# FFN block: weight sums split from the seven-product step and prepared early, output rows started ahead in the other PSUM pool with pinned matmul order

A Trainium2 kernel in Tile, reviewed for correctness before it was run.

## The reference

~~~python
import math
import jax, jax.numpy as jnp
from jax import lax
import numpy as np
D_MODEL = 1024
BATCH = 1
SEQ = 512
DEPTH = 2
DA_HEADS = 4
DA_QK_DIM = 64
DA_V_DIM = 2 * DA_QK_DIM
RET_HEADS = 4
RET_QK_DIM = 64
RET_V_DIM = 64
RET_CHUNK = 128
SC_WIDTH = 256
SC_GROUPS = 4
CONV_W = 3
D_FF = 2816
REL_BUCKETS = 32
REL_MAX_DIST = 128
ROPE_THETA = 10000.0
Q_BLOCK = 128
EPS = 1e-6
N_BRANCH = 3
DA_QK_W = DA_HEADS * 2 * DA_QK_DIM
DA_V_W = DA_HEADS * DA_V_DIM
RET_QK_W = RET_HEADS * RET_QK_DIM
RET_V_W = RET_HEADS * RET_V_DIM
IN_SPLITS = (DA_QK_W, DA_QK_W, DA_V_W,
             RET_QK_W, RET_QK_W, RET_V_W, RET_V_W,
             SC_WIDTH, SC_WIDTH, SC_WIDTH,
             N_BRANCH * D_MODEL)
IN_WIDTH = 2 * DA_QK_W + DA_V_W + 2 * RET_QK_W + 2 * RET_V_W + 3 * SC_WIDTH + N_BRANCH * D_MODEL
kernel_name = "hybrid_gated_diffattn_retention_shortconv"
def rmsnorm(x, g):
    xf = x.astype(jnp.float32)
    y = xf * lax.rsqrt(jnp.mean(xf * xf, axis=-1, keepdims=True) + EPS)
    return (y * g.astype(jnp.float32)).astype(x.dtype)
def causal_dwconv(x, w, b):
    S = x.shape[1]
    K = w.shape[0]
    xp = jnp.pad(x, ((0, 0), (K - 1, 0), (0, 0)))
    y = b + xp[:, 0:S] * w[0]
    for k in range(1, K):
        y = y + xp[:, k:k + S] * w[k]
    return y
def rel_bucket(n):
    max_exact = REL_BUCKETS // 2
    nf = jnp.maximum(n, 1).astype(jnp.float32)
    large = max_exact + (jnp.log(nf / max_exact) / math.log(REL_MAX_DIST / max_exact)
                         * (REL_BUCKETS - max_exact)).astype(jnp.int32)
    large = jnp.minimum(large, REL_BUCKETS - 1)
    return jnp.where(n < max_exact, n, large)
def rotary(x, pos):
    d = x.shape[-1]
    half = d // 2
    inv = ROPE_THETA ** (-jnp.arange(half, dtype=jnp.float32) / half)
    ang = pos.astype(jnp.float32)[:, None] * inv[None, :]
    cos = jnp.cos(ang)[None, :, None, :]
    sin = jnp.sin(ang)[None, :, None, :]
    xf = x.astype(jnp.float32)
    x1, x2 = xf[..., :half], xf[..., half:]
    return jnp.concatenate([x1 * cos - x2 * sin, x2 * cos + x1 * sin], axis=-1)
def diff_attention(q, k, v, lam, bias_dist):
    B, S, H = q.shape[0], q.shape[1], q.shape[2]
    qh = jnp.transpose(q, (0, 2, 3, 1, 4)).astype(jnp.float32)
    kh = jnp.transpose(k, (0, 2, 3, 1, 4)).astype(jnp.float32)
    vh = jnp.transpose(v, (0, 2, 1, 3)).astype(jnp.float32)
    kpos = jnp.arange(S)
    neg = jnp.finfo(jnp.float32).min
    def block(i):
        start = i * Q_BLOCK
        qb = lax.dynamic_slice_in_dim(qh, start, Q_BLOCK, axis=3)
        dist = (start + jnp.arange(Q_BLOCK))[:, None] - kpos[None, :]
        bias = jnp.transpose(bias_dist[jnp.maximum(dist, 0)], (2, 0, 1)).astype(jnp.float32)
        s = jnp.einsum('bhmqd,bhmkd->bhmqk', qb, kh) + bias[None, :, None]
        s = jnp.where(dist >= 0, s, neg)
        p = jax.nn.softmax(s, axis=-1)
        a = p[:, :, 0] - lam * p[:, :, 1]
        return jnp.einsum('bhqk,bhke->bhqe', a, vh)
    out = lax.map(block, jnp.arange(S // Q_BLOCK))
    return jnp.transpose(out, (1, 0, 3, 2, 4)).reshape(B, S, H, -1)
def retention(q, k, v):
    B, S, H, dk = q.shape
    dv = v.shape[-1]
    C = RET_CHUNK
    N = S // C
    lg = jnp.log(1.0 - 2.0 ** (-5.0 - jnp.arange(H, dtype=jnp.float32)))
    to_chunks = lambda t: jnp.transpose(t.astype(jnp.float32).reshape(B, N, C, H, t.shape[-1]), (0, 3, 1, 2, 4))
    qc, kc, vc = to_chunks(q), to_chunks(k), to_chunks(v)
    idx = jnp.arange(C, dtype=jnp.float32)
    diff = idx[:, None] - idx[None, :]
    d_intra = jnp.where(diff[None] >= 0, jnp.exp(lg[:, None, None] * jnp.maximum(diff, 0.0)[None]), 0.0)
    inner = jnp.einsum('bhncd,bhnjd->bhncj', qc, kc) * d_intra[None, :, None]
    inner = jnp.einsum('bhncj,bhnje->bhnce', inner, vc)
    k_dec = kc * jnp.exp(lg[:, None] * (C - 1 - idx)[None])[None, :, None, :, None]
    kv = jnp.einsum('bhncd,bhnce->nbhde', k_dec, vc)
    chunk_decay = jnp.exp(lg * C)[None, :, None, None]
    def step(R, kv_n):
        return R * chunk_decay + kv_n, R
    _, R_prev = lax.scan(step, jnp.zeros((B, H, dk, dv), jnp.float32), kv)
    q_dec = qc * jnp.exp(lg[:, None] * (idx + 1.0)[None])[None, :, None, :, None]
    cross = jnp.einsum('bhncd,nbhde->bhnce', q_dec, R_prev)
    o = inner + cross
    return jnp.transpose(o, (0, 2, 3, 1, 4)).reshape(B, S, H, dv)
def setup_inputs(seed: int = 0) -> dict:
    key = jax.random.key(seed)
    ks = jax.random.split(key, 24)
    f32 = jnp.float32
    nrm = lambda k, shape, s: jax.random.normal(k, shape, f32) * s
    gain = lambda k, shape: 1.0 + 0.05 * jax.random.normal(k, shape, f32)
    return {
        "x": nrm(ks[0], (BATCH, SEQ, D_MODEL), 1.0),
        "rel_bias": nrm(ks[1], (REL_BUCKETS, DA_HEADS), 0.5),
        "norm_mix_g": gain(ks[2], (DEPTH, D_MODEL)),
        "w_in": nrm(ks[3], (DEPTH, D_MODEL, IN_WIDTH), D_MODEL ** -0.5),
        "b_gate": nrm(ks[4], (DEPTH, N_BRANCH * D_MODEL), 0.02),
        "da_q_norm_g": gain(ks[5], (DEPTH, DA_QK_DIM)),
        "da_k_norm_g": gain(ks[6], (DEPTH, DA_QK_DIM)),
        "da_lambda": nrm(ks[7], (DEPTH, 4, DA_QK_DIM), 0.1),
        "da_subln_g": gain(ks[8], (DEPTH, DA_V_DIM)),
        "ret_norm_g": gain(ks[9], (DEPTH, RET_V_DIM)),
        "sc_conv_w": nrm(ks[10], (DEPTH, CONV_W, SC_WIDTH), CONV_W ** -0.5),
        "sc_conv_b": nrm(ks[11], (DEPTH, SC_WIDTH), 0.02),
        "w_branch_da": nrm(ks[12], (DEPTH, DA_V_W, D_MODEL), DA_V_W ** -0.5),
        "w_branch_ret": nrm(ks[13], (DEPTH, RET_V_W, D_MODEL), RET_V_W ** -0.5),
        "w_branch_sc": nrm(ks[14], (DEPTH, SC_WIDTH, D_MODEL), SC_WIDTH ** -0.5),
        "w_out": nrm(ks[15], (DEPTH, D_MODEL, D_MODEL), 0.5 * D_MODEL ** -0.5),
        "norm_ffn_g": gain(ks[16], (DEPTH, D_MODEL)),
        "w_ffn_in": nrm(ks[17], (DEPTH, D_MODEL, 2 * D_FF), D_MODEL ** -0.5),
        "ffn_conv_w": nrm(ks[18], (DEPTH, CONV_W, D_FF), CONV_W ** -0.5),
        "ffn_conv_b": nrm(ks[19], (DEPTH, D_FF), 0.02),
        "w_ffn_out": nrm(ks[20], (DEPTH, D_FF, D_MODEL), 0.5 * D_FF ** -0.5),
    }
def reference(x, rel_bias, norm_mix_g, w_in, b_gate, da_q_norm_g, da_k_norm_g, da_lambda,
              da_subln_g, ret_norm_g, sc_conv_w, sc_conv_b, w_branch_da, w_branch_ret,
              w_branch_sc, w_out, norm_ffn_g, w_ffn_in, ffn_conv_w, ffn_conv_b, w_ffn_out):
    B, S, D = x.shape
    pos = jnp.arange(S)
    bias_dist = rel_bias[rel_bucket(pos)]
    offs = np.cumsum(IN_SPLITS)[:-1].tolist()
    for l in range(DEPTH):
        h = rmsnorm(x, norm_mix_g[l])
        proj = jnp.einsum('bsd,de->bse', h, w_in[l])
        (da_q, da_k, da_v, r_q, r_k, r_v, r_g,
         sc_b, sc_c, sc_x, gate_pre) = jnp.split(proj, offs, axis=-1)
        lam_init = 0.8 - 0.6 * math.exp(-0.3 * l)
        lp = da_lambda[l].astype(jnp.float32)
        lam = jnp.exp(jnp.sum(lp[0] * lp[1])) - jnp.exp(jnp.sum(lp[2] * lp[3])) + lam_init
        q = rmsnorm(da_q.reshape(B, S, DA_HEADS, 2, DA_QK_DIM), da_q_norm_g[l]) * (DA_QK_DIM ** -0.5)
        k = rmsnorm(da_k.reshape(B, S, DA_HEADS, 2, DA_QK_DIM), da_k_norm_g[l])
        v = da_v.reshape(B, S, DA_HEADS, DA_V_DIM)
        o_da = diff_attention(q, k, v, lam, bias_dist)
        o_da = (rmsnorm(o_da, da_subln_g[l]) * (1.0 - lam_init)).astype(x.dtype).reshape(B, S, DA_V_W)
        rq = rotary(r_q.reshape(B, S, RET_HEADS, RET_QK_DIM), pos)
        rk = rotary(r_k.reshape(B, S, RET_HEADS, RET_QK_DIM), pos) * (RET_QK_DIM ** -0.5)
        rv = r_v.reshape(B, S, RET_HEADS, RET_V_DIM)
        o_ret = rmsnorm(retention(rq, rk, rv), ret_norm_g[l]).reshape(B, S, RET_V_W)
        o_ret = (o_ret * jax.nn.silu(r_g.astype(jnp.float32))).astype(x.dtype)
        o_sc = sc_b * causal_dwconv(sc_c * sc_x, sc_conv_w[l], sc_conv_b[l])
        gates = jax.nn.sigmoid((gate_pre + b_gate[l]).astype(jnp.float32)).astype(x.dtype)
        gates = gates.reshape(B, S, N_BRANCH, D)
        y = (gates[:, :, 0] * jnp.einsum('bse,ed->bsd', o_da, w_branch_da[l])
             + gates[:, :, 1] * jnp.einsum('bse,ed->bsd', o_ret, w_branch_ret[l])
             + gates[:, :, 2] * jnp.einsum('bse,ed->bsd', o_sc, w_branch_sc[l]))
        x = x + jnp.einsum('bsd,de->bse', y, w_out[l])
        h = rmsnorm(x, norm_ffn_g[l])
        gu = jnp.einsum('bsd,df->bsf', h, w_ffn_in[l])
        g_ff, u_ff = gu[..., :D_FF], gu[..., D_FF:]
        g_ff = causal_dwconv(g_ff, ffn_conv_w[l], ffn_conv_b[l])
        x = x + jnp.einsum('bsf,fd->bsd', jax.nn.silu(g_ff) * u_ff, w_ffn_out[l])
    return x
_drawn_inputs = setup_inputs
def setup_inputs(seed=0):
    import zlib
    import numpy as np
    out = dict(_drawn_inputs(seed))
    spreads = {}
    factors = {'b_gate': 8.0,
     'da_q_norm_g': 3.538,
     'da_k_norm_g': 3.935,
     'da_subln_g': 3.94,
     'ret_norm_g': 4.405,
     'sc_conv_b': 7.136,
     'ffn_conv_b': 7.273}
    for name, (base, spread) in spreads.items():
        noise = np.random.default_rng([zlib.crc32(name.encode()), seed]).standard_normal(out[name].shape)
        drawn = base * np.exp(spread * noise) if base else spread * noise
        out[name] = __import__('jax').numpy.asarray(drawn.astype(out[name].dtype))
    for name, factor in factors.items():
        out[name] = (out[name] * factor).astype(out[name].dtype)
    return out
~~~

## The kernel before

This version passed the check below.

~~~python
import math
from contextlib import ExitStack
import numpy as np
import concourse.bass as bass
import concourse.tile as tile
from concourse import mybir
from concourse.masks import make_identity
from concourse._compat import with_exitstack
F32 = mybir.dt.float32
F32R = mybir.dt.float32r
I32 = mybir.dt.int32
AF = mybir.ActivationFunctionType
ALU = mybir.AluOpType
AX = mybir.AxisListType
PSUM = bass.MemoryType.PSUM
DRAM = bass.MemoryType.DRAM
P = 128
D = 1024
S = 512
DEPTH = 2
KT = D // P
ST = S // P
H = 4
DFF = 2816
FT = DFF // P
GROUPS = (5, 9, 8)
HALF = S // 2
BUCKETS = 32
MAX_DIST = 128
EPS = 1e-6
BIG = 1.0e30
NTU = 30
STATS = 2
WARM = 11
SINGLE = 1
FILL = 80
SOME = 5
COVER = 3.9
DONE = object()
HL = 3
NN = 9
G_MIX, G_FFN, B_GATE, G_Q, G_K, G_SUB, G_RET = 0, 8, 16, 40, 41, 42, 43
SC_W, SC_B, FF_W, FF_B, NPAR = 44, 50, 52, 118, 140
@with_exitstack
def trunk(ctx, tc, xT, wr, wh, wt, wda, wret, wsc, wo, wf, w2, par, lamp, relb, onehot, mask, rope, gtab, out):
    nc = tc.nc
    V, A, G, T = nc.vector, nc.scalar, nc.gpsimd, nc.tensor
    cp = ctx.enter_context(tc.tile_pool(name="cp", bufs=1))
    wp = ctx.enter_context(tc.tile_pool(name="wp", bufs=3))
    tp = ctx.enter_context(tc.tile_pool(name="tp", bufs=1))
    sp = ctx.enter_context(tc.tile_pool(name="sp", bufs=4))
    ctx.enter_context(tc.tile_pool(name="edge", bufs=1, side="right")).tile([P, 8], F32, name="edge")
    phase = [None]
    pm = ctx.enter_context(tc.tile_pool(name="pm", bufs=4, space=PSUM))
    pa = ctx.enter_context(tc.tile_pool(name="pa", bufs=4, space=PSUM))
    dr = ctx.enter_context(tc.tile_pool(name="dr", bufs=1, space=DRAM))
    def temp(name, w=S):
        return tp.tile([P, w], F32, tag="s", name=name, bufs=6, padded_shape=[P, S])
    def gslot(name):
        return phase[0].tile([P, S], F32, tag="g", name=name, bufs=9)
    def pairN(name):
        return tp.tile([P, 2, S], F32R, tag="N", name=name, bufs=NN)
    def pairA(name, w=S):
        return phase[0].tile([P, 2, w], F32R, tag="aT", name=name, bufs=2, padded_shape=[P, 2, S])
    def slotX(name):
        return tp.tile([P, 2, S], F32R, tag="x", name=name, bufs=KT)
    def wide(name, dt=F32R):
        return tp.tile([P, ST, 256], dt, tag="N", name=name, bufs=NN)
    def run(steps):
        for _ in steps:
            pass
    def weave(first, second):
        due = 0.0
        for _ in first:
            due += COVER
            while due > 0.0:
                cost = next(second, None)
                if cost is None:
                    break
                due -= cost
        run(second)
    def staggered(tasks):
        t = 0
        while tasks:
            live = []
            for start, task in tasks:
                if start <= t and next(task, DONE) is DONE:
                    continue
                live.append((start, task))
            tasks = live
            t += 1
            yield
    def small(n, name):
        return sp.tile([P, n], F32, tag=f"s{n}", name=name, bufs=8)
    def main(name):
        return pm.tile([P, S], F32, tag="main", name=name)
    def aux(name):
        return pa.tile([P, S], F32, tag="aux", name=name)
    starting = [True]
    def ordered(i):
        if starting[0]:
            tc.keep_in_program_order(i)
        return i
    def load_w(src, name):
        n = int(np.prod(src.shape[1:]))
        with tc.high_priority():
            raw = wp.tile([P, n], F32, tag="raw", bufs=4, name="raw_" + name, padded_shape=[P, D])
            ordered(nc.sync.dma_start(raw if len(src.shape) == 2 else raw.rearrange("p (b n) -> p b n", b=src.shape[1]), src))
        return raw
    def split_w(raw, name):
        n = int(np.prod(raw.shape[1:]))
        with tc.high_priority():
            tag, bufs = ("", HL) if 2 * n > D else ("b", 2)
            hi, lo = [
                wp.tile([P, n], F32R, tag=t + tag, name=f"{t}_{name}", padded_shape=[P, D if n > D // 2 else D // 2], bufs=bufs)
                for t in ("hi", "lo")
            ]
            flat = len(raw.shape) == 2
            h, w = [t if flat else t.rearrange("p (b n) -> p b n", b=raw.shape[1]) for t in (hi, lo)]
            A.copy(h, raw)
            V.tensor_tensor(w, raw, h.bitcast(F32), ALU.subtract)
        return hi, lo
    def weights(src, name):
        return split_w(load_w(src, name), name)
    def mm3(o, a, b, start, stop, more=False):
        T.matmul(o, a[0], b[0], start=start, stop=False, skip_group_check=more)
        T.matmul(o, a[0], b[1], start=False, stop=False, skip_group_check=more)
        T.matmul(o, a[1], b[0], start=False, stop=stop, skip_group_check=more)
    def split(src, hi, lo, g=None):
        if g is None:
            A.copy(hi, src)
            V.tensor_tensor(lo, src, hi.bitcast(F32), ALU.subtract)
        else:
            A.activation(hi, src, AF.Copy, scale=g)
            V.scalar_tensor_tensor(lo, src, g, hi.bitcast(F32), ALU.mult, ALU.subtract)
        return hi, lo
    def split2(src, t, g=None):
        n = src.shape[-1]
        return split(src, t[:, 0, :n], t[:, 1, :n], g)
    ident = cp.tile([P, P], F32, name="ident")
    ones = cp.tile([P, P], F32, name="ones")
    cp.tile([P, FILL], F32, name="fill")
    x = [cp.tile([P, S], F32, name=f"x{k}") for k in range(KT)]
    mask_t = cp.tile([P, P], F32, name="mask_t")
    make_identity(nc, ident)
    G.memset(ones, 1.0)
    warm = cp.tile([P, 32], F32, name="warm")
    A.activation(warm[:, 0:1], ones[:, 0:1], AF.Tanh)
    ps = pa.tile([P, S], F32, tag="aux", name="ps_warm")
    for _ in range(WARM):
        T.matmul(ps[:, :P], ones, ones, start=True, stop=True)
    pars = [cp.tile([P, NPAR], F32, name=f"par{l}") for l in range(DEPTH)]
    with tc.high_priority():
        ordered(nc.sync.dma_start(pars[0], par[0]))
    def load_x(k):
        with tc.high_priority():
            ordered(nc.sync.dma_start(x[k], xT[:, k]))
    gtab_t = cp.tile([P, ST, 8], F32, name="gtab_t")
    def constants():
        for l in range(1, DEPTH):
            nc.sync.dma_start(pars[l], par[l])
        nc.sync.dma_start(gtab_t, gtab)
        nc.sync.dma_start(mask_t, mask)
    line = dr.tile([H, 640], F32, name="line")
    def biases():
        rb = cp.tile([BUCKETS + 1, 16], F32, name="rb")[:, :H]
        V.memset(rb[BUCKETS : BUCKETS + 1], -BIG)
        G.dma_start(rb[:BUCKETS], relb)
        for a, b in ((0, 512), (512, 640)):
            oh = temp(f"oh{a}", b - a)[: BUCKETS + 1]
            G.dma_start(oh, onehot[:, a:b])
            ps = aux(f"psb{a}")
            T.matmul(ps[:H, : b - a], rb, oh, start=True, stop=True)
            row = temp(f"line{a}", b - a)[:H]
            V.tensor_copy(row, ps[:H, : b - a])
            G.dma_start(line[:, a:b], row)
    pads = [cp.tile([P, S + 2], F32, name=f"pad{i}") for i in range(2)]
    for t in pads:
        G.memset(t[:, 0:2], 0.0)
    def rsqrt(f, v, n, name):
        t = sp.tile([P, n], F32, tag=f"nt{n}", name=f"nt{name}", bufs=2)
        V.tensor_scalar(t.bitcast(I32), v.bitcast(I32), 1, None, ALU.logical_shift_right)
        V.tensor_scalar(f.bitcast(I32), t.bitcast(I32), -1.0, float(0x5F3759DF), ALU.mult, ALU.add)
        for _ in range(3):
            V.scalar_tensor_tensor(t, f, -0.5, f, ALU.mult, ALU.mult)
            V.tensor_tensor(t, t, v, ALU.mult)
            V.scalar_tensor_tensor(f, t, 1.5, f, ALU.add, ALU.mult)
    def split_x(l, which, name, k):
        return split2(x[k], slotX(f"xs{k}{name}"), pars[l][:, which + k : which + k + 1])
    def norm_x(name):
        *_, last = norm_steps(name)
        return last
    pinned, turned, late = [False], [None], ExitStack()
    def begin(i):
        if pinned[0]:
            tc.keep_in_program_order(i)
        return i
    def norm_steps(name):
        ss = temp(f"ss{name}")
        A.activation(ss, x[0], AF.Square)
        for k in range(1, KT):
            sq = temp(f"sq{k}{name}")
            A.activation(sq, x[k], AF.Square)
            V.tensor_tensor(ss, ss, sq, ALU.add)
        ps = aux(f"pss{name}")
        for st in range(ST):
            i = T.matmul(ps[:, st : st + 1], ss[:, st * P : (st + 1) * P], ones[:, 0:1], start=True, stop=True)
            if not st:
                begin(i)
        yield i
        ms = small(4, f"ms{name}")
        V.tensor_scalar(ms, ps[:, 0:4], 1.0 / D, EPS, ALU.mult, ALU.add)
        r = sp.tile([P, 4], F32, tag="r", name=f"r{name}", bufs=2)
        rsqrt(r, ms, 4, name)
        pr = transposes(lambda st: r[:, st : st + 1].broadcast_to([P, P]), f"pr{name}")
        rB = sp.tile([P, S], F32, tag="rB", name=f"rB{name}", bufs=1)
        A.copy(rB, pr)
        yield r, rB
    def project(xg, ps, w, at=None, between=None):
        for k, xk in enumerate(xg):
            if k == at:
                pinned[0] = True
                late.enter_context(tc.issue_after(between().ins))
                pinned[0] = False
            sl = slice(k * P, (k + 1) * P)
            mm3(ps, (w[0][:, sl], w[1][:, sl]), xk, k == 0, k == len(xg) - 1)
    def rms_cols(sq, n, scale, name):
        ms = small(n, f"ms{name}")
        V.tensor_reduce(ms, sq, AX.X, ALU.add)
        V.tensor_scalar(ms, ms, scale, EPS, ALU.mult, ALU.add)
        f = small(n, f"f{name}")
        rsqrt(f, ms, n, name)
        return f
    def transposes(src, name):
        ps = aux(name)
        for st in range(ST):
            i = T.transpose(ps[:, st * P : (st + 1) * P], src(st), ident)
            if not st:
                begin(i)
        turned[0] = i
        return ps
    def conv(dst, padt, wcol, bcol):
        A.activation(dst, padt[:, 2 : S + 2], AF.Identity, bias=bcol, scale=wcol(2))
        V.scalar_tensor_tensor(dst, padt[:, 1 : S + 1], wcol(1), dst, ALU.mult, ALU.add)
        V.scalar_tensor_tensor(dst, padt[:, 0:S], wcol(0), dst, ALU.mult, ALU.add)
    def layer(l):
        with tc.tile_pool(name=f"mix{l}", bufs=1, reuse_waits="tile", side="right") as mp:
            phase[0] = mp
            mix(l, mp)
        with tc.tile_pool(name=f"ffn{l}", bufs=1, reuse_waits="tile", side="right") as fp:
            ffn(l, fp)
    def mix(l, mp):
        pt = pars[l]
        L = f"L{l}"
        klz = mp.tile([P, 2, S], F32R, name=f"klz{L}")
        state = mp.tile([P, 2, ST - 1, P], F32R, name=f"state{L}")
        qz = [mp.tile([P, ST, 2, P], F32R, name=f"qz{a}{L}") for a in range(2)]
        rope_t = mp.tile([P, 2, ST, 64], F32, name=f"rope{L}")
        bias_t = mp.tile([P, H, S], F32, name=f"bias{L}")
        G.memset(state.bitcast(F32), 0.0)
        G.memset(klz.bitcast(F32), 0.0)
        for t in qz:
            G.memset(t.bitcast(F32), 0.0)
        def back(h, n):
            at = bias_t[:, h, n - 1 : n]
            return bass.AP(at.tensor, at.offset, [at.ap[0], (-1, n)])
        def tables():
            at = line[:, 0:1]
            G.dma_start(bias_t, bass.AP(at.tensor, at.offset, [[1, P], [640, H], [1, S]]))
        lam_init = 0.8 - 0.6 * math.exp(-0.3 * l)
        xg = []
        if l:
            xg = [split_x(l, G_MIX, f"m{L}", k) for k in range(KT)]
        def natural(src, w, name, evacuate):
            ps = [main(f"pn{name}{st}")[:, :w] for st in range(ST)]
            for u in range(4):
                for ks in (((2 * u,), (2 * u + 1,)) if u < SINGLE and len(xg) < KT else ((2 * u, 2 * u + 1),)):
                    new = range(len(xg), max(len(xg), KT if ks[-1] == 5 else ks[-1] + 1))
                    for k in new:
                        load_x(k)
                    cols = slice((ks[0] % 2) * w, (ks[-1] % 2 + 1) * w)
                    raw = load_w(src[u, :, cols], f"n{name}{ks[0]}")
                    with tc.high_priority():
                        for k in new:
                            xg.append(split_x(l, G_MIX, f"m{L}", k))
                    hi, lo = split_w(raw, f"n{name}{ks[0]}")
                    if len(xg) == KT:
                        starting[0] = False
                    for st in range(ST):
                        cols = slice(st * P, (st + 1) * P)
                        for j, k in enumerate(ks):
                            sl = slice(j * w, (j + 1) * w)
                            mm3(
                                ps[st],
                                (xg[k][0][:, cols], xg[k][1][:, cols]),
                                (hi[:, sl], lo[:, sl]),
                                k == 0,
                                k == KT - 1,
                            )
                        if ks[-1] == KT - 1:
                            evacuate(st, ps[st])
                yield w / 100.0
        rr = []
        g8 = lambda t: t.rearrange("p (g d) -> p g d", d=64)
        def evacuate_rqk(st, ps):
            pre = temp(f"pre{st}{L}")
            V.tensor_tensor(g8(pre), g8(ps), rret[:, st].unsqueeze(2).broadcast_to([P, 8, 64]), ALU.mult)
            t = gslot(f"rr{st}{L}")
            tb = temp(f"tb{st}{L}")
            cs = rope_t[:, 0, st].unsqueeze(1).broadcast_to([P, 8, 64])
            sn = rope_t[:, 1, st].unsqueeze(1).broadcast_to([P, 8, 64])
            V.tensor_tensor(g8(t), g8(pre), cs, ALU.mult)
            V.tensor_tensor(g8(tb)[:, :, 0:32], g8(pre)[:, :, 32:64], sn[:, :, 0:32], ALU.mult)
            V.tensor_tensor(g8(tb)[:, :, 32:64], g8(pre)[:, :, 0:32], sn[:, :, 32:64], ALU.mult)
            V.tensor_tensor(t, t, tb, ALU.add)
            rr.append(t)
        first = natural(wr[l, 0], S, f"rqk{L}", evacuate_rqk)
        for _ in range(STATS):
            next(first)
        if not l:
            for _ in range(3 - STATS):
                next(first)
            constants()
        nc.sync.dma_start(rope_t, rope)
        r, rB = norm_x(f"m{L}")
        r2 = small(4, f"r2{L}")
        V.tensor_tensor(r2, r, r, ALU.mult)
        V.tensor_scalar(r2, r2, 1.0 / 64, None, ALU.mult)
        rh = small(4, f"rh{L}")
        V.tensor_scalar(rh, r, 0.5, None, ALU.mult)
        rqk = sp.tile([P, ST, 2, 2], F32, tag="rqk", name=f"rqk{L}", bufs=2)
        rb_ = r.unsqueeze(2).broadcast_to([P, ST, 2])
        V.tensor_scalar(rqk[:, :, 0], rb_, -0.125, None, ALU.mult)
        V.tensor_scalar(rqk[:, :, 1], rb_, 1.0, None, ALU.mult)
        rret = sp.tile([P, ST, 8], F32, tag="rret", name=f"rret{L}", bufs=2)
        V.tensor_tensor(rret, gtab_t, r.unsqueeze(2).broadcast_to([P, ST, 8]), ALU.mult)
        run(first)
        if not l:
            biases()
        tables()
        lpt = temp(f"lam{L}", 256).rearrange("p (a d) -> p a d", d=64)
        G.dma_start(lpt, lamp[l].partition_broadcast(P))
        lp = temp(f"lp{L}", 128).rearrange("p (a d) -> p a d", a=2)
        V.tensor_tensor(lp, lpt[:, 0::2], lpt[:, 1::2], ALU.mult)
        ls = small(2, f"ls{L}")
        V.tensor_reduce(ls, lp, AX.X, ALU.add)
        A.activation(ls, ls, AF.Exp)
        nlam = sp.tile([P, 1], F32, tag="nlam", name=f"nlam{L}", bufs=2)
        V.tensor_tensor(nlam, ls[:, 1:2], ls[:, 0:1], ALU.subtract)
        V.tensor_scalar(nlam, nlam, -lam_init, None, ALU.add)
        rv = [pairN(f"rv{b}{L}").rearrange("p a (s e) -> p a s e", s=2) for b in range(2)]
        sg = wide(f"sg{L}", F32)
        def evacuate_rvg(st, ps):
            A.activation(sg[:, st], ps[:, 256:512], AF.Tanh, scale=rh[:, st : st + 1])
            split(ps[:, 0:256], rv[st // 2][:, 0, st % 2], rv[st // 2][:, 1, st % 2], r[:, st : st + 1])
            V.scalar_tensor_tensor(sg[:, st], sg[:, st], 1.0, ps[:, 256:512], ALU.add, ALU.mult)
        run(natural(wr[l, 1], S, f"rvg{L}", evacuate_rvg))
        qkv = [None] * H
        def head_chunk(h):
            nat = wide(f"nat{h}{L}", F32)
            v = pairN(f"v{h}{L}")
            ms = small(16, f"msqk{h}{L}")
            def evacuate(st, ps):
                sl = slice(st * P, (st + 1) * P)
                A.copy(nat[:, st], ps[:, 0:256])
                A.activation(ps[:, 0:256], ps[:, 0:256], AF.Square)
                split(ps[:, 256:384], v[:, 0, sl], v[:, 1, sl], r[:, st : st + 1])
                V.tensor_reduce(ms[:, 4 * st : 4 * st + 4], g8(ps[:, 0:256]), AX.X, ALU.add)
            qkv[h] = nat, v
            yield from natural(wh[l, h], 384, f"h{h}{L}", evacuate)
            m4 = ms.rearrange("p (s g) -> p s g", g=4)
            V.tensor_tensor(m4, m4, r2.unsqueeze(2).broadcast_to([P, ST, 4]), ALU.mult)
            V.tensor_scalar(ms, ms, EPS, None, ALU.add)
            f = small(16, f"fqk{h}{L}")
            rsqrt(f, ms, 16, f"qk{h}{L}")
            yield 0.5
            V.tensor_tensor(f, f, rqk.rearrange("p s a b -> p (s a b)"), ALU.mult)
            n4 = nat.rearrange("p s (g d) -> p (s g) d", d=64)
            V.tensor_tensor(n4, n4, f.unsqueeze(2).broadcast_to([P, 16, 64]), ALU.mult)
        om = [None] * KT
        def attention(h):
            while not ready[h]:
                next(rest)
            nat, v = qkv[h]
            halves = slice(0, 64), slice(64, P)
            gq, gk = pt[:, G_Q : G_Q + 1], pt[:, G_K : G_K + 1]
            qs2, kh2 = pairN(f"q{h}{L}"), pairN(f"k{h}{L}")
            ps = transposes(lambda st: nat[:, st, 0:P], f"pt0{h}{L}")
            for m in range(2):
                a, b = halves[m], halves[1 - m]
                A.activation(qs2[a, m], ps[a], AF.Copy, scale=gq[a])
                V.scalar_tensor_tensor(qs2[b, m], ps[a], gq[a], qs2[a, m].bitcast(F32), ALU.mult, ALU.subtract)
            ps = transposes(lambda st: nat[:, st, P : 2 * P], f"pt1{h}{L}")
            for m in range(2):
                a, b = halves[m], halves[1 - m]
                A.activation(kh2[a, m], ps[a], AF.Copy, scale=gk[a])
                A.activation(kh2[b, m], ps[a], AF.Copy, scale=gk[a])
                V.scalar_tensor_tensor(klz[a, m], ps[a], gk[a], kh2[a, m].bitcast(F32), ALU.mult, ALU.subtract)
            yield
            yield
            o = mp.tile([P, S], F32, tag="o", name=f"o{h}{L}", bufs=2)
            zs = sp.tile([P, 4], F32, tag="zs", name=f"zs{h}{L}", bufs=2)
            ms = sp.tile([P, 4], F32, tag="mso", name=f"mso{h}{L}", bufs=2)
            st_ = [{} for _ in range(ST)]
            def scores(i):
                W = (i + 1) * P
                nm = f"{h}{i}{L}"
                qs = slice(i * P, (i + 1) * P)
                z = small(2, f"z{nm}")
                e = []
                pS2 = [aux(f"pS{m}{nm}") for m in range(2)]
                for m in range(2):
                    T.matmul(pS2[m][:, :W], qs2[:, m, qs], kh2[:, m, :W], start=True, stop=False)
                    T.matmul(pS2[m][:, :W], qs2[:, m, qs], klz[:, m, :W], start=False, stop=True)
                for m, pS in enumerate(pS2):
                    s_ = temp(f"s{m}{nm}", W)
                    mn = small(1, f"mn{m}{nm}")
                    V.tensor_tensor_reduce(s_, pS[:, :W], back(h, W), 1.0, 3.0e38, ALU.add, ALU.min, mn)
                    A.activation(s_, s_, AF.Exp, bias=mn, scale=-1.0, accum_out=z[:, m : m + 1])
                    e.append(s_)
                st_[i].update(z=z, e=e)
            def combine(i):
                z, e = st_[i]["z"], st_[i]["e"]
                c = small(2, f"c{h}{i}{L}")
                V.reciprocal(c, z)
                V.tensor_copy(zs[:, i : i + 1], c[:, 0:1])
                V.scalar_tensor_tensor(c[:, 1:2], c[:, 1:2], nlam, z[:, 0:1], ALU.mult, ALU.mult)
                V.scalar_tensor_tensor(e[0], e[1], c[:, 1:2], e[0], ALU.mult, ALU.add)
            def turn(i):
                W = (i + 1) * P
                e = st_[i]["e"]
                pT = aux(f"pT{h}{i}{L}")
                for J in range(i + 1):
                    T.transpose(pT[:, J * P : (J + 1) * P], e[0][:, J * P : (J + 1) * P], ident)
                st_[i]["a"] = split2(pT[:, :W], pairA(f"aT{h}{i}{L}"))
            def values(i):
                if i % 2 == 0:
                    st_[0]["po"] = aux(f"po{i}{h}{L}").rearrange("p (i a e) -> p i a e", i=2, a=2)
                oi = st_[0]["po"][:, i % 2]
                ah, al = st_[i]["a"]
                qs = slice(i * P, (i + 1) * P)
                for J in range(i + 1):
                    js = slice(J * P, (J + 1) * P)
                    T.matmul(oi, ah[:, js], v[:, :, js], start=J == 0, stop=False)
                    T.matmul(oi[:, 0], al[:, js], v[:, 0, js], start=False, stop=J == i)
                A.copy(o[:, qs], oi[:, 0])
                V.tensor_tensor(o[:, qs], o[:, qs], oi[:, 1], ALU.add)
                A.activation(oi[:, 0], o[:, qs], AF.Square, scale=zs[:, i : i + 1], accum_out=ms[:, i : i + 1])
            for t in range(ST + 1):
                if t < ST:
                    scores(t)
                if t:
                    turn(t - 1)
                yield
                if t < ST:
                    combine(t)
                if t:
                    values(t - 1)
                yield
            V.tensor_scalar(ms, ms, 1.0 / P, EPS, ALU.mult, ALU.add)
            f = small(4, f"fo{h}{L}")
            rsqrt(f, ms, 4, f"o{h}{L}")
            V.scalar_tensor_tensor(f, f, 1.0 - lam_init, zs, ALU.mult, ALU.mult)
            V.tensor_tensor(
                o.rearrange("p (g d) -> p g d", d=P),
                o.rearrange("p (g d) -> p g d", d=P),
                f.unsqueeze(2).broadcast_to([P, 4, P]),
                ALU.mult,
            )
            yield
            yield
            ps = transposes(lambda st: o[:, st * P : (st + 1) * P], f"pto{h}{L}")
            om[h] = split2(ps, pairN(f"om{h}{L}"), pt[:, G_SUB : G_SUB + 1])
            yield
        kn = (wide(f"knh{L}"), wide(f"knl{L}"))
        def retention(p):
            if p == 0:
                for st in range(ST):
                    split(rr[st][:, 256:512], kn[0][:, st], kn[1][:, st])
            rT = []
            for c in (p, 2 + p):
                ps = transposes(lambda st: rr[st][:, c * P : (c + 1) * P], f"ptr{c}{L}")
                rT.append(split2(ps, pairN(f"rT{c}{L}")))
            rq, rk = rT
            for hh in range(2):
                b = slice(hh * 64, (hh + 1) * 64)
                A.copy(qz[0][b, :, hh], rq[0][b].bitcast(F32).rearrange("p (n i) -> p n i", n=ST))
                V.tensor_copy(qz[1][b, :, hh], rq[1][b].bitcast(F32).rearrange("p (n i) -> p n i", n=ST))
            yield
            yield
            es = slice(p * P, (p + 1) * P)
            pR = [aux(f"pR{b}{p}{L}").rearrange("p (n a e) -> p n a e", n=2, a=2) for b in range(2)]
            R = temp(f"R{p}{L}", 3 * P)
            R3 = R.rearrange("p (n e) -> p n e", e=P)
            for m in range(ST - 1):
                Rm, v2 = pR[m // 2][:, m % 2], rv[m // 2][:, :, m % 2, es]
                T.matmul(Rm, kn[0][:, m, es], v2, start=True, stop=False)
                T.matmul(Rm[:, 0], kn[1][:, m, es], v2[:, 0], start=False, stop=True)
            for b, ms in enumerate((slice(0, 2), slice(2, 3))):
                A.copy(R3[:, ms], pR[b][:, : ms.stop - ms.start, 0])
                V.tensor_tensor(R3[:, ms], R3[:, ms], pR[b][:, : ms.stop - ms.start, 1], ALU.add)
            V.tensor_tensor(R[:, P : 2 * P], R[:, P : 2 * P], R[:, 0:P], ALU.add)
            V.tensor_tensor(R[:, 2 * P : 3 * P], R[:, 2 * P : 3 * P], R[:, P : 2 * P], ALU.add)
            for hh in range(2):
                b = slice(hh * 64, (hh + 1) * 64)
                split(R3[b, :, b], state[b, 0, :, b], state[b, 1, :, b])
            o = temp(f"onr{p}{L}")
            ov = o.rearrange("p (n h d) -> p n h d", n=ST, h=2)
            PT = [None, None]
            def scores(b):
                pS = aux(f"pS{p}{b}{L}")
                for n in (2 * b, 2 * b + 1):
                    ns = slice(n * P, (n + 1) * P)
                    mm3(pS[:, n % 2 * 256 : n % 2 * 256 + 256], (rk[0][:, ns], rk[1][:, ns]), (qz[0][:, n], qz[1][:, n]), True, True)
                d_ = temp(f"rd{p}{b}{L}")
                V.tensor_tensor(
                    d_.rearrange("p (n i) -> p n i", n=ST),
                    pS.rearrange("p (n i) -> p n i", n=ST),
                    mask_t.unsqueeze(1).broadcast_to([P, ST, P]),
                    ALU.mult,
                )
                PT[b] = split2(d_, pairA(f"PT{p}{b}{L}"))
            def values(b):
                po = aux(f"por{p}{b}{L}").rearrange("p (n h a e) -> p n h a e", n=2, h=2, a=2)
                for n in (2 * b, 2 * b + 1):
                    ns = slice(n * P, (n + 1) * P)
                    on = po[:, n % 2]
                    for hh in range(2):
                        hs = slice((2 * p + hh) * 64, (2 * p + hh + 1) * 64)
                        cols = slice((n % 2 * 2 + hh) * P, (n % 2 * 2 + hh + 1) * P)
                        T.matmul(on[:, hh], PT[b][0][:, cols], rv[b][:, :, n % 2, hs], start=hh == 0, stop=False)
                        T.matmul(on[:, hh, 0], PT[b][1][:, cols], rv[b][:, 0, n % 2, hs], start=False, stop=n == 0 and hh == 1)
                    if n:
                        mm3(on[:, :, 0], (rq[0][:, ns], rq[1][:, ns]), (state[:, 0, n - 1], state[:, 1, n - 1]), False, True)
                oh = ov[:, 2 * b : 2 * b + 2]
                A.copy(oh, po[:, :, :, 0])
                V.tensor_tensor(oh, oh, po[:, :, :, 1], ALU.add)
            scores(0)
            yield
            scores(1)
            yield
            values(0)
            yield
            values(1)
            o8 = o.rearrange("p (g d) -> p g d", d=64)
            sq = temp(f"sqr{p}{L}")
            sqv = sq.rearrange("p (g d) -> p g d", d=64)
            A.activation(sqv, o8, AF.Square)
            f = rms_cols(sqv, 8, 1.0 / 64, f"r{p}{L}")
            yield
            fv = f.rearrange("p (n a) -> p n a", a=2)
            V.tensor_tensor(fv, fv, rh.unsqueeze(2).broadcast_to([P, ST, 2]), ALU.mult)
            V.tensor_tensor(o8, o8, f.unsqueeze(2).broadcast_to([P, 8, 64]), ALU.mult)
            onv = o.rearrange("p (n e) -> p n e", n=ST)
            V.tensor_tensor(onv, onv, sg[:, :, es], ALU.mult)
            yield
            yield
            ps = transposes(lambda st: o[:, st * P : (st + 1) * P], f"ptor{p}{L}")
            om[4 + p] = split2(ps, mp.tile([P, 2, S], F32R, name=f"omr{p}{L}"), pt[:, G_RET : G_RET + 1])
            yield
        def proj_T(u, name):
            w = weights(wt[l, u], f"t{L}{u}")
            ps = main(f"pt{name}")
            project(xg, ps, w)
            return ps
        def shortconv(j):
            ev = []
            for b in (1, 2, 0):
                if ev:
                    yield 5.2
                e = gslot(f"sc{b}{j}{L}")
                V.tensor_tensor(e, proj_T(2 * b + j, f"sc{b}{j}{L}"), rB, ALU.mult)
                ev.append(e)
            padt = pads[j]
            V.tensor_tensor(padt[:, 2 : S + 2], ev[0], ev[1], ALU.mult)
            y = gslot(f"scy{j}{L}")
            wc = SC_W + 3 * j
            conv(y, padt, lambda t: pt[:, wc + t : wc + t + 1], pt[:, SC_B + j : SC_B + j + 1])
            V.tensor_tensor(y, y, ev[2], ALU.mult)
            om[6 + j] = split2(y, pairN(f"oms{j}{L}"))
            yield 5.2
        bh = sp.tile([P, 24], F32, tag="bh", name=f"bh{L}", bufs=1)
        V.tensor_scalar(bh, pt[:, B_GATE : B_GATE + 24], 0.5, None, ALU.mult)
        def gate(b, d):
            j = b * KT + d
            t = gslot(f"gt{j}{L}")
            V.tensor_tensor(t, proj_T(6 + j, f"g{j}{L}"), rB, ALU.mult)
            A.activation(t, t, AF.Tanh, bias=bh[:, j : j + 1], scale=0.5)
            return t
        def branch(t, d, b, w, ks, mats):
            ps = main(f"pb{d}{b}{L}")
            for n, k in enumerate(ks):
                sl = slice(k * P, (k + 1) * P)
                mm3(ps, (w[0][:, sl], w[1][:, sl]), mats[n], n == 0, n == len(ks) - 1)
            V.scalar_tensor_tensor(t, t, 1.0, ps, ALU.add, ALU.mult)
        acc = [None] * KT
        def side(b, src, mats):
            for d in range(KT):
                t = gate(b, d)
                yield 5.2
                if d % 2 == 0:
                    w = weights(src[l, d // 2], f"b{b}{L}{d}")
                branch(t, d, b, w, range(2 * (d % 2), 2 * (d % 2) + 2), mats())
                if acc[d] is None:
                    acc[d] = t
                else:
                    V.tensor_tensor(acc[d], acc[d], t, ALU.add)
                yield 1.3
        ready = [False] * H
        def filler():
            side2 = side(2, wsc, lambda: om[6:8])
            def some(n):
                for _ in range(n):
                    yield next(side2)
            between = (shortconv(0), shortconv(1), some(SOME))
            for h in range(H):
                yield from head_chunk(h)
                ready[h] = True
                if h < H - 1:
                    yield from between[h]
            yield from side2
            yield from side(1, wret, lambda: om[4:6])
        rest = filler()
        weave(staggered([(4 * p, retention(p)) for p in range(2)] + [(6 + 8 * h, attention(h)) for h in range(H)]), rest)
        y = []
        for d in range(KT):
            t = gate(0, d)
            branch(t, d, 0, weights(wda[l, d], f"bd{L}{d}"), range(4), om[0:4])
            V.tensor_tensor(t, acc[d], t, ALU.add)
            y.append(split2(t, pairN(f"y{d}{L}")))
        for e in range(KT):
            w = weights(wo[l, e], f"o{L}{e}")
            ps = main(f"po{e}{L}")
            project(y, ps, w)
            V.scalar_tensor_tensor(x[e], ps, 0.5, x[e], ALU.mult, ALU.add)
    def ffn(l, fp):
        pt = pars[l]
        L = f"L{l}"
        xg = [split_x(l, G_FFN, f"f{L}", k) for k in range(KT)]
        steps = norm_steps(f"f{L}")
        norm = []
        def rooted():
            with tc.high_priority():
                norm.append(next(steps)[1])
            return turned[0]
        def summed():
            with tc.high_priority():
                return next(steps)
        X = [fp.tile([P, 2, 7, HALF], F32R, name=f"X{k}{L}") for k in range(KT // 2)]
        def sums4(name):
            return fp.tile([P, 4, HALF], F32, tag="sum", name=name, bufs=2)
        def halves(k):
            n = []
            for j in (k, k + KT // 2):
                t = temp(f"xn{j}{L}")
                V.scalar_tensor_tensor(t, x[j], pt[:, G_FFN + j : G_FFN + j + 1], norm[0], ALU.mult, ALU.mult)
                n.append(t)
            b11, b12, b21, b22 = n[0][:, :HALF], n[0][:, HALF:], n[1][:, :HALF], n[1][:, HALF:]
            t = sums4(f"xt{k}{L}")
            V.tensor_tensor(t[:, 0], b11, b12, ALU.subtract)
            V.scalar_tensor_tensor(t[:, 1], t[:, 0], -1.0, b22, ALU.mult, ALU.subtract)
            V.tensor_tensor(t[:, 2], b22, b12, ALU.subtract)
            V.scalar_tensor_tensor(t[:, 3], t[:, 1], -1.0, b21, ALU.mult, ALU.subtract)
            flat = lambda a: a.rearrange("p a s -> p (a s)")
            split(b11, X[k][:, 0, 0], X[k][:, 1, 0])
            split(n[1], flat(X[k][:, 0, 1:3]), flat(X[k][:, 1, 1:3]))
            split(flat(t), flat(X[k][:, 0, 3:7]), flat(X[k][:, 1, 3:7]))
        def plain(f):
            both = wf[l, f].rearrange("p (b n) -> p b n", n=S)
            ps = main(f"pg{f}{L}")
            project(xg, ps, split_w(load_w(both[:, 1::2], f"fg{L}{f}"), f"fg{L}{f}"), *(() if f else (6, summed)))
            pu = main(f"pu{f}{L}")
            wu = split_w(load_w(both[:, 0::2], f"fu{L}{f}"), f"fu{L}{f}")
            if not f:
                project(xg, pu, wu, 5, rooted)
            padt = pads[f % 2]
            V.tensor_tensor(padt[:, 2 : S + 2], ps, norm[0], ALU.mult)
            c = temp(f"c{f}{L}")
            wc = FF_W + 3 * f
            conv(c, padt, lambda t: pt[:, wc + t : wc + t + 1], pt[:, FF_B + f : FF_B + f + 1])
            A.activation(c, c, AF.Silu)
            if f:
                project(xg, pu, wu)
            u = temp(f"u{f}{L}")
            V.tensor_tensor(u, pu, norm[0], ALU.mult)
            V.tensor_tensor(u, u, c, ALU.mult)
            return split2(u, pairN(f"act{f}{L}"))
        def seven(f):
            upper, lower = [load_w(wf[l, f, :, b * D : (b + 1) * D], f"f{b}{L}{f}") for b in range(2)]
            a21, a11, a22, a12 = upper[:, :S], upper[:, S:], lower[:, :S], lower[:, S:]
            with tc.high_priority():
                w11 = split_w(a11, f"fa{L}{f}")
                s31 = fp.tile([P, 2, S], F32, tag="sum", name=f"s31{f}{L}", bufs=2)
                V.tensor_tensor(s31[:, 0], a21, a11, ALU.add)
                V.tensor_tensor(s31[:, 1], a21, a22, ALU.add)
                h31, l31 = slotX(f"h31{f}{L}"), slotX(f"l31{f}{L}")
                split(s31, h31, l31)
                s24 = fp.tile([P, 2, S], F32, tag="sum", name=f"s24{f}{L}", bufs=2)
                V.tensor_tensor(s24[:, 0], s31[:, 1], a11, ALU.add)
                V.tensor_tensor(s24[:, 1], s24[:, 0], a12, ALU.add)
                h24, l24 = slotX(f"h24{f}{L}"), slotX(f"l24{f}{L}")
                split(s24, h24, l24)
                w2212 = split_w(lower, f"fb{L}{f}")
            w22, w12 = [tuple(t[:, b * S : (b + 1) * S] for t in w2212) for b in range(2)]
            def product(o, w, b, start, stop):
                for k in range(KT // 2):
                    sl = slice(k * P, (k + 1) * P)
                    mm3(o, (w[0][:, sl], w[1][:, sl]), (X[k][:, 0, b], X[k][:, 1, b]), start and k == 0, stop and k == KT // 2 - 1, True)
            a = main(f"pa{f}{L}")[:, :HALF]
            b = main(f"pb{f}{L}")
            padt = pads[f % 2]
            u = temp(f"u{f}{L}")
            product(a, w11, 0, True, True)
            A.copy(padt[:, 2 : HALF + 2], a)
            product(b[:, HALF:], (h31[:, 1], l31[:, 1]), 3, True, True)
            A.copy(u[:, HALF:], b[:, HALF:])
            product(a, (h24[:, 0], l24[:, 0]), 4, False, True)
            A.copy(padt[:, HALF + 2 : S + 2], a)
            product(b[:, HALF:], (h24[:, 1], l24[:, 1]), 2, False, True)
            product(a, (h31[:, 0], l31[:, 0]), 5, False, True)
            V.tensor_tensor(u[:, HALF:], u[:, HALF:], a, ALU.add)
            product(b[:, :HALF], w12, 1, False, True)
            V.tensor_tensor(padt[:, 2 : S + 2], padt[:, 2 : S + 2], b, ALU.add)
            product(a, w22, 6, False, True)
            A.copy(u[:, :HALF], a)
            c = temp(f"c{f}{L}")
            wc = FF_W + 3 * f
            conv(c, padt, lambda t: pt[:, wc + t : wc + t + 1], pt[:, FF_B + f : FF_B + f + 1])
            A.activation(c, c, AF.Silu)
            V.tensor_tensor(u, u, c, ALU.mult)
            return split2(u, pairN(f"act{f}{L}"))
        def rows(grp, f0, act, d):
            ps = main(f"p2{grp}{d}{L}")
            width = len(act)
            edge = min(width, KT // 2) if width > KT else 0
            for a, b in ((0, edge), (edge, width)):
                if a < b:
                    w = weights(w2[l, d, :, (f0 + a) * P : (f0 + b) * P], f"w2{L}{grp}{d}{a}")
                    for n in range(a, b):
                        sl = slice((n - a) * P, (n - a + 1) * P)
                        mm3(ps, (w[0][:, sl], w[1][:, sl]), act[n], n == 0, n == width - 1)
            V.scalar_tensor_tensor(x[d], ps, -1.0 if grp else 1.0, x[d], ALU.mult, ALU.add)
            if l == DEPTH - 1 and grp == len(GROUPS) - 1:
                nc.sync.dma_start(out[:, d], x[d])
        f0 = 0
        todo = list(range(KT // 2))
        for grp, width in enumerate(GROUPS):
            act = []
            for f in range(f0, f0 + width):
                act.append(seven(f) if grp else plain(f))
                if f == 1:
                    late.close()
                if grp == 0 and f and todo:
                    halves(todo.pop(0))
            for d in range(KT):
                rows(grp, f0, act, d)
            f0 += width
    for l in range(DEPTH):
        layer(l)
def _consts():
    f = np.float32
    onehot = np.zeros((BUCKETS + 1, 640), f)
    half = BUCKETS // 2
    for n in range(640):
        dist = n - 127
        if dist < 0:
            onehot[BUCKETS, n] = -1.0
            continue
        b = dist
        if dist >= half:
            b = half + int(math.log(dist / half) / math.log(MAX_DIST / half) * (BUCKETS - half))
            b = min(b, BUCKETS - 1)
        onehot[b, n] = -1.0
    inv = (f(10000.0) ** (-np.arange(32, dtype=f) / f(32))).astype(f)
    ang = (np.arange(S, dtype=f)[:, None] * inv[None, :]).astype(f).astype(np.float64)
    cs, sn = np.cos(ang), np.sin(ang)
    table = np.stack([np.concatenate([cs, cs], 1), np.concatenate([-sn, sn], 1)], 0).astype(f)
    rope = np.ascontiguousarray(table.reshape(2, ST, P, 64).transpose(2, 0, 1, 3))
    mask = (np.arange(P)[None, :] >= np.arange(P)[:, None]).astype(f)
    pos = np.arange(S, dtype=np.float64)
    gtab = np.zeros((P, ST, 4, 2), f)
    for c in range(4):
        for b in range(2):
            g = np.float64(np.log1p(-(2.0 ** (-5.0 - (2 * (c % 2) + b)))))
            col = np.exp(g * pos) if c < 2 else np.exp(-g * pos) / 8.0
            gtab[:, :, c, b] = col.reshape(ST, P).T
    return onehot, mask, rope, gtab.reshape(P, ST, 8)
def _layout(i):
    C = np.ascontiguousarray
    def cols(w, n):
        L, kk, _ = w.shape
        return C(w.reshape(L, kk // P, P, n, P).transpose(0, 3, 2, 1, 4)).reshape(L, n, P, kk)
    w_in = i["w_in"]
    nat = np.concatenate([w_in[:, :, o + h * P : o + (h + 1) * P] for h in range(H) for o in (0, 512, 1024)], 2)
    def rows(w, n, width):
        return C(w.reshape(DEPTH, 4, 2, P, n, width).transpose(0, 4, 1, 3, 2, 5)).reshape(DEPTH, n, 4, P, 2 * width)
    def two(w):
        return C(cols(w, KT).reshape(DEPTH, 4, 2, P, 256).transpose(0, 1, 3, 2, 4)).reshape(DEPTH, 4, P, 512)
    a = {}
    a["xT"] = C(i["x"][0].T.reshape(KT, P, S).transpose(1, 0, 2))
    a["wr"] = rows(w_in[:, :, 1536:2560], 2, S)
    a["wh"] = rows(nat, H, 384)
    a["wt"] = cols(w_in[:, :, 2560:], NTU)
    a["wda"] = cols(i["w_branch_da"], KT)
    a["wret"] = two(i["w_branch_ret"])
    a["wsc"] = two(i["w_branch_sc"])
    a["wo"] = cols(i["w_out"], KT)
    wf = i["w_ffn_in"].reshape(DEPTH, 2, KT // 2, P, 2, FT, P)[:, :, :, :, ::-1].transpose(0, 5, 3, 1, 4, 2, 6)
    a["wf"] = C(wf).reshape(DEPTH, FT, P, 2 * KT * P)
    a["w2"] = cols(i["w_ffn_out"], KT)
    par = np.zeros((DEPTH, P, NPAR), np.float32)
    par[:, :, G_MIX : G_MIX + 8] = i["norm_mix_g"].reshape(DEPTH, KT, P).transpose(0, 2, 1)
    par[:, :, G_FFN : G_FFN + 8] = i["norm_ffn_g"].reshape(DEPTH, KT, P).transpose(0, 2, 1)
    par[:, :, B_GATE : B_GATE + 24] = i["b_gate"].reshape(DEPTH, 24, P).transpose(0, 2, 1)
    par[:, :, G_Q] = np.concatenate([i["da_q_norm_g"]] * 2, 1)
    par[:, :, G_K] = np.concatenate([i["da_k_norm_g"]] * 2, 1)
    par[:, :, G_SUB] = i["da_subln_g"]
    par[:, :, G_RET] = np.concatenate([i["ret_norm_g"]] * 2, 1)
    par[:, :, SC_W : SC_W + 6] = i["sc_conv_w"].reshape(DEPTH, 3, 2, P).transpose(0, 3, 2, 1).reshape(DEPTH, P, 6)
    par[:, :, SC_B : SC_B + 2] = i["sc_conv_b"].reshape(DEPTH, 2, P).transpose(0, 2, 1)
    par[:, :, FF_W : FF_W + 66] = i["ffn_conv_w"].reshape(DEPTH, 3, FT, P).transpose(0, 3, 2, 1).reshape(DEPTH, P, 66)
    par[:, :, FF_B : FF_B + 22] = i["ffn_conv_b"].reshape(DEPTH, FT, P).transpose(0, 2, 1)
    a["par"] = par
    a["lamp"] = C(i["da_lambda"])
    a["relb"] = C(i["rel_bias"])
    a["onehot"], a["mask"], a["rope"], a["gtab"] = _consts()
    return a
_ORDER = ["xT", "wr", "wh", "wt", "wda", "wret", "wsc", "wo", "wf", "w2", "par", "lamp", "relb", "onehot", "mask", "rope", "gtab"]
def kernel(**inputs):
    import concourse.bacc as _bacc
    from concourse.bass_utils import run_bass_kernel_spmd as _run
    arrays = _layout({k: np.asarray(v) for k, v in inputs.items()})
    nc = _bacc.Bacc("TRN2", target_bir_lowering=False, num_devices=1, dynamic_dma_scratch_size=4096)
    maps, args = {}, []
    for name in _ORDER:
        a = arrays[name]
        maps[f"in_{name}"] = a
        args.append(nc.dram_tensor(f"in_{name}", a.shape, mybir.dt.from_np(a.dtype), kind="ExternalInput").ap())
    args.append(nc.dram_tensor("out_0", (P, KT, S), F32, kind="ExternalOutput").ap())
    with tile.TileContext(nc, schedule_with_timeline_sim=True) as tc:
        trunk(tc, *args)
    r = _run(nc, [maps], core_ids=[0])
    got = r.results[0]["out_0"]
    return np.ascontiguousarray(got.transpose(1, 0, 2).reshape(D, S).T)[None]
~~~

## The change

The change aims to keep the tensor engine fed at the borders between FFN groups. `seven` is cut in two: `sums` loads and combines the weights one step ahead, and the first two sets of the next group are prepared during the current group's output rows. `rows` becomes a generator that accumulates all but the last activation and then pauses, so one or two rows can start while that activation is still being finished. Row accumulators move from the `main` PSUM pool to `aux`, and their matmuls are kept in program order.

~~~diff
--- before.py
+++ after.py
@@ -23,8 +23,10 @@
 H = 4
 DFF = 2816
 FT = DFF // P
 GROUPS = (5, 9, 8)
+AHEAD = (2, 1, 1)
+EARLY = (2, 5)
 HALF = S // 2
 BUCKETS = 32
 MAX_DIST = 128
 EPS = 1e-6
@@ -121,12 +123,13 @@
             V.tensor_tensor(w, raw, h.bitcast(F32), ALU.subtract)
         return hi, lo
     def weights(src, name):
         return split_w(load_w(src, name), name)
-    def mm3(o, a, b, start, stop, more=False):
-        T.matmul(o, a[0], b[0], start=start, stop=False, skip_group_check=more)
-        T.matmul(o, a[0], b[1], start=False, stop=False, skip_group_check=more)
-        T.matmul(o, a[1], b[0], start=False, stop=stop, skip_group_check=more)
+    def mm3(o, a, b, start, stop, more=False, queue=False):
+        for i, (p, q) in enumerate(((0, 0), (0, 1), (1, 0))):
+            t = T.matmul(o, a[p], b[q], start=start and i == 0, stop=stop and i == 2, skip_group_check=more)
+            if queue:
+                tc.keep_in_program_order(t)
     def split(src, hi, lo, g=None):
         if g is None:
             A.copy(hi, src)
             V.tensor_tensor(lo, src, hi.bitcast(F32), ALU.subtract)
@@ -684,9 +687,9 @@
             u = temp(f"u{f}{L}")
             V.tensor_tensor(u, pu, norm[0], ALU.mult)
             V.tensor_tensor(u, u, c, ALU.mult)
             return split2(u, pairN(f"act{f}{L}"))
-        def seven(f):
+        def sums(f):
             upper, lower = [load_w(wf[l, f, :, b * D : (b + 1) * D], f"f{b}{L}{f}") for b in range(2)]
             a21, a11, a22, a12 = upper[:, :S], upper[:, S:], lower[:, :S], lower[:, S:]
             with tc.high_priority():
                 w11 = split_w(a11, f"fa{L}{f}")
@@ -699,9 +702,11 @@
                 V.tensor_tensor(s24[:, 0], s31[:, 1], a11, ALU.add)
                 V.tensor_tensor(s24[:, 1], s24[:, 0], a12, ALU.add)
                 h24, l24 = slotX(f"h24{f}{L}"), slotX(f"l24{f}{L}")
                 split(s24, h24, l24)
-                w2212 = split_w(lower, f"fb{L}{f}")
+            return lower, w11, h31, l31, h24, l24
+        def seven(f, lower, w11, h31, l31, h24, l24):
+            w2212 = split_w(lower, f"fb{L}{f}")
             w22, w12 = [tuple(t[:, b * S : (b + 1) * S] for t in w2212) for b in range(2)]
             def product(o, w, b, start, stop):
                 for k in range(KT // 2):
                     sl = slice(k * P, (k + 1) * P)
@@ -729,32 +734,47 @@
             A.activation(c, c, AF.Silu)
             V.tensor_tensor(u, u, c, ALU.mult)
             return split2(u, pairN(f"act{f}{L}"))
         def rows(grp, f0, act, d):
-            ps = main(f"p2{grp}{d}{L}")
+            ps = aux(f"p2{grp}{d}{L}")
             width = len(act)
             edge = min(width, KT // 2) if width > KT else 0
             for a, b in ((0, edge), (edge, width)):
                 if a < b:
                     w = weights(w2[l, d, :, (f0 + a) * P : (f0 + b) * P], f"w2{L}{grp}{d}{a}")
                     for n in range(a, b):
+                        if n == width - 1:
+                            yield
                         sl = slice((n - a) * P, (n - a + 1) * P)
-                        mm3(ps, (w[0][:, sl], w[1][:, sl]), act[n], n == 0, n == width - 1)
+                        mm3(ps, (w[0][:, sl], w[1][:, sl]), act[n], n == 0, n == width - 1, queue=True)
             V.scalar_tensor_tensor(x[d], ps, -1.0 if grp else 1.0, x[d], ALU.mult, ALU.add)
             if l == DEPTH - 1 and grp == len(GROUPS) - 1:
                 nc.sync.dma_start(out[:, d], x[d])
         f0 = 0
         todo = list(range(KT // 2))
+        made = {}
         for grp, width in enumerate(GROUPS):
             act = []
             for f in range(f0, f0 + width):
-                act.append(seven(f) if grp else plain(f))
+                if grp:
+                    for n in (f, f + 1):
+                        if n < f0 + width and n not in made:
+                            made[n] = sums(n)
+                    act.append(seven(f, *made[f]))
+                else:
+                    act.append(plain(f))
                 if f == 1:
                     late.close()
                 if grp == 0 and f and todo:
                     halves(todo.pop(0))
+            begun = [rows(grp, f0, act, d) for d in range(KT)]
+            for d in range(AHEAD[grp]):
+                next(begun[d])
             for d in range(KT):
-                rows(grp, f0, act, d)
+                run(begun[d])
+                if d in EARLY and grp + 1 < len(GROUPS):
+                    n = f0 + width + EARLY.index(d)
+                    made[n] = sums(n)
             f0 += width
     for l in range(DEPTH):
         layer(l)
 def _consts():
~~~

## The check

The check is the build for the chip, then a run in the instruction-level simulator with its race detector on. The run must end, and the outputs must be finite and agree with the reference within bounds. The ways it can end:

A. it passes
B. a data race: two accesses to the same memory (SBUF, PSUM or DRAM) that nothing orders, a PSUM bank conflict among them
C. a semaphore race: a wait that different increments can meet, or an increment or clear that is not ordered with a wait and can change what the wait sees
D. deadlock or hang: instructions wait on each other for ever, whether the build finds the cycle, the simulator stops, or the run times out
E. NaN or inf turns up in an output or on the way
F. wrong values: finite, but they differ from the reference by more than the check allows
G. a read of memory that was never written or still holds another tile's data, or an access out of bounds
H. the build refuses the kernel: no space, an operand or instruction that the hardware rules do not allow, or a check of the builder such as low-precision accumulation
I. the chip stops the program with an error

## The review, before the run

The risk is slot lifetime, because no arithmetic or layout changes. The tags below are walked with their real counts.

**`hib`/`lob`, 2 slots (the doubtful place).** `split_w(a11)` has n = 512. Since `2 * n > D` is false, `w11` uses the "b" tag.
- Border 0→1: rows have width 5, so n = 640 and they use the large tag. `w11` of 5 and 6 fill both "b" slots harmlessly.
- Border 1→2: width 9 gives `edge = 4`, so each row's first piece is also n = 512 and needs a "b" slot. First writes run r0, r1, r2, w11(14), r3, r4, r5, w11(15), r6, r7.
- At r6 both slots are held by w11(14) and w11(15), whose last readers are the first products of `seven(14)` and `seven(15)`, traced after r7.

So r6 can get a slot only if `product(a, w11, 0, True, True)` of 14 is issued before r6's matmuls. That product needs w11(14), the `X` tiles and a `main` bank. All are available: rows now use `aux`, and `seven(13)` holds at most two of four `main` banks. It does not need `w2212`. Its matmuls are not marked, because `queue` defaults to False.

The remaining question is whether marking r6's matmuls holds back later unmarked ones. The existing `project` uses `tc.issue_after(between().ins)` in addition to pinning through `begin`. That would be almost redundant if `keep_in_program_order` already held later instructions. The likely meaning is that a marked matmul does not overtake earlier ones, and then the product may slip ahead, free the slot, and r6 and r7 take it in turn. If the mark held both sides, this would be a slot deadlock at build.

**`raw`, 4 slots.** `lower` now stays unsplit until `seven`. At worst lower14 and lower15 hold two slots, leaving two to rotate. r6's two pieces occupy those. The 640-column piece can split to the large tag and release, so nothing closes a cycle except through the "b" wait above.

**Large `hi`/`lo`, 3 slots.** `AHEAD[0]` = 2 leaves two rows paused, each holding one pair. The last activation's own weights are traced earlier, so they do not need the third. `w2212` takes its slot after r7, in order.

**`x`, 8 slots.** Each `sums` takes four. sums(5) waits for `xg`, whose last reader is `plain(4)`. sums(7) is traced after `seven(5)`, which frees four. At most two sets are alive.

**`sum`, 2 slots.** `s31` and `s24` are both consumed inside `sums`. The `xt` tiles from `halves` come earlier.

**`N`, 9 slots.** Group 1 fills all nine. Activation 14 waits until row 7 has read them. A `seven(14)` that runs early stalls only at its final `split2`, after w11 is released.

**PSUM.** `main` and `aux` have four banks each. At most two rows are paused, each accumulating in its own bank with start at n = 0 and stop at `width - 1`. The Trainium skill's page "PSUM — Partial Sum Buffer" says a start flag clears bits only in its own bank and quadrants, so interleaved rows do not disturb each other.

**Generator.** The yield fires exactly once, at `n == width - 1`, also in the two-piece case. `run(begun[d])` finishes both started and fresh rows. Every row ends in its update of `x[d]` and, at the end, its output DMA.

**Dictionary.** The early keys are 5, 6 and 14, 15. The loop's `n not in made` test avoids duplicates, and `n < f0 + width` bounds it. The returned six-tuple matches the parameters of `seven`.

**`mm3`.** The order of products and the start and stop flags equal the old three lines. `T.matmul` results were already passed to `keep_in_program_order` by `begin`.

**Residual.** `halves` reads `x[j]` before any row is traced, so the update of `x[d]` stays behind it.

**Numerics, NaN, bounds.** The sums, their order and the slices are unchanged. No new tile is read before it is written. SBUF and PSUM footprints are the same.

Least trusted: the "b" weight tag at the border of groups 1 and 2.

A 77%, B 2%, C 1%, D 14%, E 1%, F 2%, G 1%, H 2%, I 0%.

Forecast: A.

## The result

The version passed the check. It also gave the right result on a Trainium2 chip.

## Why

**Two "b" weight slots at the border of groups 1 and 2.** `GROUPS` gives group 1 nine activations, so in `rows` `edge` is 4 and each row's first piece has n = 512. In `split_w`, `2 * n > D` is then false, and the piece shares `bufs = 2` with `w11`.

With `EARLY = (2, 5)` the first writes in code order are rows 0, 1, 2, `w11` of 14, rows 3, 4, 5, `w11` of 15, rows 6, 7. Row 6 therefore finds both slots held by tiles whose last reader is the `product(a, w11, 0, True, True)` of their own activation. In code order row 6, the waiter, stands before that product, which frees the slot. It can proceed only if one of these products is scheduled ahead of it, and that of activation 14 comes first in code order.

That product can go early:
- It needs `w11`, the `X` tiles and a `main` bank, but not `w2212`.
- `queue` defaults to False in `mm3`, so it carries no mark.
- The rows draw their bank from `ps = aux(f"p2{grp}{d}{L}")`.

The build found no deadlock. By the slot count and the code order of first writes, such a product must have gone ahead, so the marks on row 6 did not hold it back. Once row 6 has one slot and has read it, row 7 can take the same slot.

Two slips would have closed this cycle (neither run):
- Leaving the rows in `main`: row 6's bank would come before `a` of activation 14 in that tag, while row 6 waited for the product that writes `a`.
- Pinning the products as well, if pinned matmuls keep code order.

**Three large weight slots and the paused rows.** In group 0, `AHEAD` pauses two rows before their last activation. Each holds one 640-column pair, so one slot is left. The weights of `plain(4)` are traced earlier and depend on no row.

With four rows ahead, the fourth would need a pair that row 0 frees only at its last activation. Those matmuls are traced, and pinned, after the fourth row's first ones. If pinned matmuls keep code order, that would be a cycle (not run).

**`raw`, four slots.** `lower` of 14 and 15 stay unsplit until `seven`, which leaves two slots. Row 6's first piece may sit in one while it waits. The second piece goes to the large tag and releases its slot. The product being waited for reads no `raw` tile.

**`x`, eight slots.** One call of `sums` takes four. The loop makes f and f + 1 before `seven(f)`, and the set for f + 2 is traced after `seven(f)`. Two sets fill the tag exactly.

**PSUM accumulation.** Paused rows are in different `aux` banks, and `aux` has four. The yield stands before the last `mm3`. A row's start is thus in the first part and its stop in the second, with nothing else accumulating in that bank.

**Values.** `mm3` forms the same three products in the same order, and its start and stop flags fall on the first and third as before. `sums` returns six values that `seven(f, *made[f])` takes in the same order. The `halves` calls read `x[j]` before any row is traced, so the row updates of `x[d]` come after them.

**Not settled.** The definition of `tc.keep_in_program_order` is not shown. The pass fits a mark that orders marked instructions among themselves. It also fits one that only keeps a marked instruction from overtaking earlier ones. No run with a part left out is shown, and nothing shown measures whether the change saves time.

## On a chip

The Trainium skill's page "PSUM — Partial Sum Buffer" says a process leaves data and written-bits in PSUM for the next kernel and that the chip raises no error when one group clears another's bits, so on a chip a wrong start flag shows as wrong values and not as an error. Here each row opens its bank with a start, and the chip run gave the right result. That run covers this schedule; nothing shown covers another scheduling of the same code.

## The review in hindsight

The forecast was right, and the step that decided it was the listing "r0, r1, r2, w11(14), r3, r4, r5, w11(15), r6, r7" for the two "b" slots. It showed that row 6 depends on a product traced after it, and then checked that this product needs neither `w2212` nor a bank of the rows' pool. The meaning of the mark was inferred from the existing use of `tc.issue_after` and left as a doubt, which is where the 14% for D came from. The pass supports the inference on this point.

One sentence is inexact: "A `seven(14)` that runs early stalls only at its final `split2`". It stalls sooner. `w2212` of 14 comes after row 7's second piece in the large tag, so the product with `w12` cannot precede that split. The conclusion is unaffected, because `w11` has been read by then.

## What to carry to other kernels

When a step is prepared early, list the first writes of every tag it shares in code order, and find who holds each slot when the next tile arrives. If the holder's last reader is traced later, check that the reader can be issued ahead: its inputs, its own slots in every tag, its PSUM pool and any pinned order. A row paused in the middle of its accumulation holds a weight slot and a bank, so count paused rows against both.
